# A change to a kernel

A Trainium2 kernel in raw Bass. Each change is traced through the code before it is run; then its result is given, and at the end why.

## The inputs

From the reference program:

~~~python
D_MODEL = 1024
BATCH = 1
SEQ = 1024
DEPTH = 1
MLA_HEADS = 8
QK_NOPE = 64
QK_ROPE = 32
V_HEAD = 64
Q_LORA = 256
KV_LORA = 128
ROPE_THETA = 10000.0
Q_BLOCK = 128
MLA_WIDTH = MLA_HEADS * V_HEAD
RWKV_HEADS = 8
RWKV_HEAD = 64
RWKV_WIDTH = RWKV_HEADS * RWKV_HEAD
DECAY_LORA = 64
A_LORA = 64
GATE_LORA = 128
GN_EPS = 64e-5
N_BRANCHES = 2
MIX_WIDTH = MLA_WIDTH + RWKV_WIDTH
FFN_HIDDEN = 2816
CONV_WIDTH = 3
NORM_EPS = 1e-6
MLA_COLS = Q_LORA + KV_LORA + QK_ROPE
RWKV_COLS = 3 * RWKV_WIDTH + A_LORA + 2 * DECAY_LORA + 2 * GATE_LORA
GATE_COLS = N_BRANCHES * D_MODEL
IN_COLS = MLA_COLS + RWKV_COLS + GATE_COLS
GLA_HEADS = 4
GLA_DK = 64
GLA_DV = 128
GLA_QK_WIDTH = GLA_HEADS * GLA_DK
GLA_WIDTH = GLA_HEADS * GLA_DV
GATE_RANK = 16
GATE_NORMALIZER = 16.0
CHUNK = 64
CONV_WIDTH_2 = D_MODEL // 2
CONV_GROUPS = 8
CONV_K = 3
MIX_WIDTH_2 = GLA_WIDTH + CONV_WIDTH_2
D_FF = int(math.ceil(8 * D_MODEL / 3 / 256) * 256)
COL_Q = GLA_QK_WIDTH
COL_K = GLA_QK_WIDTH
def setup_inputs(seed=0):
    out = dict(first_inputs(seed))
    for name, value in second_inputs(seed + 1).items():
        if name != "x":
            out[name + "_2"] = value
    return out
def setup_inputs(seed=0):
    import zlib
    import numpy as np
    out = dict(_drawn_inputs(seed))
    spreads = {}
    factors = {'q_a_norm_g': 8.0,
     'kv_a_norm_g': 8.0,
     'qn_norm_g': 8.0,
     'qr_norm_g': 8.0,
     'kn_norm_g': 8.0,
     'kr_norm_g': 8.0,
     'w2': 57.617,
     'ln_x_b': 14.53,
     'ffn_conv_b': 4.086,
     'b_gate_2': 8.0,
     'gla_norm_g_2': 24.45,
     'norm2_g_2': 5.06,
     'norm_f_g_2': 8.028,
     'a0': 6.959,
     'k_k': 5.621,
     'k_a': 5.123,
     'ln_x_g': 5.934,
     'norm_ffn_g': 2.739}
    for name, (base, spread) in spreads.items():
        noise = np.random.default_rng([zlib.crc32(name.encode()), seed]).standard_normal(out[name].shape)
        drawn = base * np.exp(spread * noise) if base else spread * noise
        out[name] = __import__('jax').numpy.asarray(drawn.astype(out[name].dtype))
    for name, factor in factors.items():
        out[name] = (out[name] * factor).astype(out[name].dtype)
    return out
~~~

## The kernel

This version passes the check below. Parts that the changes do not touch are left out, as marked.

~~~python
from contextlib import ExitStack
import math
import numpy as np
import concourse.bass as bass
from concourse import mybir
F32 = mybir.dt.float32
FR = mybir.dt.float32r
I32 = mybir.dt.int32
ACT = mybir.ActivationFunctionType
ALU = mybir.AluOpType
AX = mybir.AxisListType
P = 128
S = 1024
D = 1024
NT = S // P
# ... lines 16 to 18 left out
GN_EPS = 64e-5
# ... lines 20 to 26 left out
def const_table():
# ... lines 28 to 31 left out
    one, two = (r // 16) == (g // 16), (r // 32) == (g // 32)
# ... lines 33 to 51 left out
class Plan:
    def __init__(self, nc, ctx):
        self.nc, self.ctx = nc, ctx
        self.sems, self.value, self.frees, self.place, self.before, self.ends = {}, {}, {}, {}, {}, {}
# ... lines 56 to 65 left out
    def at(self, name, *key):
        if self.counting:
            return None, 1
        name, key = self.same.get((name, key), (name, key))
        return self.sems[name], self.value[name, key]
    def end(self, *label):
        if self.counting:
            return None, 1
        name, key = self.ends[label]
        return self.at(name, *key)
    def dma(self, name, *key):
        return self.mark(name, key, 16)
# ... lines 78 to 98 left out
    def wait_ge(self, sem, value):
        if sem is not None and self.seen.get(id(sem), 0) < value:
            self.seen[id(sem)] = value
            self.e.wait_ge(sem, value)
    def sig(self, name, *key, frees=None):
        self.now = (name, key)
        if frees is not None and self.plan.counting:
            self.plan.frees.setdefault(frees, []).append(self.now)
        return self.plan.mark(name, key, 1)
# ... lines 108 to 111 left out
class Count:
# ... lines 113 to 115 left out
    reciprocal = tensor_copy = memset = dma_start = then_inc = wait_ge = matmul
def interleave(*gens):
    gens = list(gens)
    while gens:
        for g in list(gens):
            try:
                next(g)
            except StopIteration:
                gens.remove(g)
# ... lines 125 to 162 left out
def v3(ap, k):
    return ap.rearrange("p (a b) -> p a b", a=k)
def bc(ap, k):
    return ap.unsqueeze(1).broadcast_to([P, k, ap.shape[1]])
def bl(ap, k):
    return ap.unsqueeze(2).broadcast_to([P, ap.shape[1], k])
def program(nc, a, out):
    ctx = ExitStack()
    with ctx:
        plan = Plan(nc, ctx)
        at, end, dma = plan.at, plan.end, plan.dma
# ... lines 174 to 182 left out
        X = region(ctx, "X", 8192)
# ... lines 184 to 192 left out
        SM, OTB = region(ctx, "SM", 1024), region(ctx, "OTB", 512)
        TCR = region(ctx, "TCR", 256, FR)
        room = ExitStack()
        HT, AR, EX = [region(room, n, w) for n, w in (("HT", 8192), ("AR", 22528), ("EX", 4096))]
# ... lines 197 to 233 left out
        ps = ctx.enter_context(nc.psum_tensor("ps", [P, 8, 512], F32))
# ... lines 235 to 246 left out
        def sm(i, n):
            return SM[:, i:i + n]
# ... lines 249 to 269 left out
        def bank(*key):
            return plan.place.get(key, BANKS[0])[1]
# ... lines 272 to 294 left out
        def tt(e, o, x, y, op):
            return e.e.tensor_tensor(o, x, y, op)
        def ts(e, o, x, s1, s2, o1, o2):
            if s2 is None:
                return e.e.tensor_scalar(o, x, s1, None, o1)
            return e.e.tensor_scalar(o, x, s1, s2, o1, o2)
# ... lines 301 to 721 left out
        def shift_ae(ae):
            mla_over(ae)
            for ft in range(16):
# ... lines 725 to 734 left out
                ae.e.activation(U1[s][0:n, :], RAW[s][0:n, 1:1025], ACT.Copy,
                                scale=C0[0:n, ft:ft + 1]).then_inc(*ae.sig("ae_rw", "u1", ft))
# ... lines 737 to 804 left out
        rw_d, o_d, oa_d, g_d, gl_d = a["rw_d"], a["o_d"], a["oa_d"], a["g_d"], a["gl_d"]
        RN, RN3 = sm(300, 64), v3(sm(300, 64), 8)
        BS3, CT3 = v3(sm(364, 64), 8), v3(sm(428, 128), 8)
# ... lines 808 to 836 left out
        def prep_ae(ae):
            ae.wait_ge(*at("ve_rw", "rn", NT - 1))
            ae.e.activation(RN, RN, ACT.Sqrt).then_inc(*ae.sig("ae_rw", "rn"))
# ... lines 840 to 845 left out
            ae.e.activation(GG, GG, ACT.Exp, scale=-EH).then_inc(*ae.sig("ae_rw", "gg"))
            ae.close("prep", "ae")
            gates_ae(ae, *GATES_AT[NT - 1])
        def prep_ve(ve):
            ve.wait_ge(*at("ae_rw", "ul", 15))
            ve.wait_ge(*at("pe_rw", "proj", 15, 1))
            ve.wait_ge(*at("dma_rows", "all"))
            ve.wait_ge(*at("ve_rw", "u", 15))
            ve.wait_ge(*at("ae_rw", "rn"))
            ts(ve, RN, RN, 1e-12, None, ALU.max, None).then_inc(*ve.sig("ve_rw", "rnmax"))
            ve.wait_ge(*at("ve_rw", "rnmax"))
            ve.e.reciprocal(RN, RN).then_inc(*ve.sig("ve_rw", "rninv"))
            ve.wait_ge(*at("ve_rw", "rninv"))
            ts(ve, RN, RN, -1.0, None, ALU.mult, None).then_inc(*ve.sig("ve_rw", "rnneg"))
            ve.wait_ge(*at("ve_rw", "rnneg"))
            for t in range(NT):
                aa, k2, kkn, bb, sgf, sgb, tm = WB[t % 2]
                if t >= 2:
                    ve.wait_ge(*at(f"dma_st{t % 2}", t - 2))
                    ve.wait_ge(*at("ve_rw", "bonus", t - 2))
# ... lines 866 to 873 left out
                tt(ve, v3(kkn, 8), v3(kkn, 8), bl(RN3[:, t, :], 64), ALU.mult).then_inc(*ve.sig("ve_rw", "kkn", t))
# ... lines 875 to 885 left out
                red(ve, BS3[:, t, :], v3(tm, 8)).then_inc(*ve.sig("ve_rw", "bonus", t))
# ... lines 887 to 921 left out
        def prep_over(e):
            for g in ("pe", "ve", "ae"):
                e.wait_ge(*end("prep", g))
# ... lines 925 to 940 left out
        def att_steps(scores, transp, pv, load, later=lambda i: None, pieces=lambda *what: None):
            load(-1)
            for _ in range(LEAD - 2):
                yield
            for c in range(4):
                pieces("k", 0, c)
            yield
            for c in range(2):
                pieces("q", 0, c)
            yield
            for i in range(66):
                if i < 64:
                    load(i)
                    for kind, ahead, c in PIECES[i % 8]:
                        n = (i // 8 if kind == "k" else i // 8 * 2) + ahead
                        if n < (8 if kind == "k" else 16):
                            pieces(kind, n, c)
                    scores(i)
                if 1 <= i <= 64:
                    transp(i - 1)
                yield
                if i < 64:
                    later(i)
                    yield
                if i % 2 and i >= 3:
                    pv((i - 3) // 2)
                    yield
        def skip(*_):
# ... lines 969 to 972 left out
        def piece_of(kind, n, c):
# ... lines 974 to 979 stand in the diff
                if u >= 2:
# ... lines 981 to 1005 left out
            return att_steps(skip, skip, skip, load)
        def att_pe(pe):
            def scores(i):
# ... lines 1009 to 1012 left out
                at_ = 256 * (i % 2) + 128 * (i % 4 // 2)
                qh, ql = [x[:, at_:at_ + P] for x in QPART[i // 4 % 2]]
# ... lines 1015 to 1028 left out
            def pv(m):
# ... lines 1030 to 1033 left out
                for j in range(8):
                    for y, cols_ in enumerate(ROWS):
# ... lines 1036 to 1048 stand in the diff
                ve.wait_ge(*at("pe_att", "sc", i))
# ... lines 1050 to 1056 stand in the diff
                ae.wait_ge(*at(f"dma_{kind}{n % 2}", n))
                cp(ae, hi, raw).then_inc(*ae.sig("ae_att", kind, n, c))
            def later(i):
# ... lines 1060 to 1063 left out
                ae.e.activation(APB[i % 2], ps[:, b:b + 2, :].rearrange("p a b -> p (a b)"), ACT.Exp,
                                bias=sm(264 + i % 4, 1), scale=SCALE,
                                accum_out=sm(272 + i % 4, 1)).then_inc(*ae.sig("ae_att", "p", i, frees=("sc", i)))
# ... lines 1067 to 1083 left out
            return att_steps(skip, transp, pv, skip, later=later, pieces=pieces)
        def att_ge(ge):
# ... lines 1086 to 1100 left out
        def scan_memory(d):
            left = [[r, 0] for r in ([AR[:, 0:14336], EX], [X, AR[:, 16384:22528], W])[d]]
# ... lines 1103 to 1116 left out
            c.E = [part(512) for _ in range(3)]
            c.Rt, c.Kt, c.Bt, c.At = c.E[0], c.E[1], part(512), part(512)
            c.D1, c.D2, c.D4 = [pair(2) for _ in range(3)]
            c.r, c.k2, c.kkn, c.bb, c.sg = [part(512) for _ in range(5)]
            c.vb = [part(512) for _ in range(2)]
            c.An, c.G1, c.G2 = [heads(256) for _ in range(3)]
# ... lines 1123 to 1125 left out
            c.H2, c.T, c.V2 = [heads(256) for _ in range(3)]
# ... lines 1127 to 1131 left out
            first = CONST.index("SU" if d == 0 else "SL") * P
            c.mask2 = CS[:, first:first + 256]
# ... lines 1134 to 1140 stand in the diff
            return v3(ps[:, b, 0:n], 4)
        def two(b):
# ... lines 1143 to 1150 left out
        def scan_sp(sp, d):
            c = SC[d]
            def load(i):
                t = tile_of(d, i)
                for dst, j in ((c.sg, 5 + d), (c.r, 0), (c.k2, 1), (c.kkn, 3)):
                    sp.e.dma_start(dst, rw_d[t, j]).then_inc(*dma(f"dma_ld{d}", i, j))
                sp.e.dma_start(c.bb, rw_d[t, 4]).then_inc(*dma(f"dma_ld{d}", i))
                if i >= 2:
                    sp.wait_ge(*at(f"pe_s{d}", "S", i - 2, 1))
                sp.e.dma_start(c.vb[i % 2], rw_d[t, 2]).then_inc(*dma(f"dma_v{d}{i % 2}", i))
            for i in range(8):
# ... lines 1162 to 1166 left out
                if i < 7:
                    sp.wait_ge(*at(f"ve_s{d}", "T", i, 2))
# ... lines 1169 to 1173 left out
                sp.wait_ge(*at(f"ve_s{d}", "om", i))
                sp.e.dma_start(o_d[d, tile_of(d, i)], c.OB).then_inc(*dma(f"dma_o{d}", i))
        def scan_pe(pe, d):
# ... lines 1177 to 1214 left out
            for i in range(8):
                v_ = c.vb[i % 2]
                for n, x_ in enumerate((c.At, c.Rt, c.Bt, c.Kt)):
# ... lines 1218 to 1220 left out
                    if n < 2:
                        pe.wait_ge(*at(VEs, "AR"[n], i))
# ... lines 1223 to 1228 left out
                for u in range(2):
                    b = take(pe, PEs, "An", i, u, n=2, banks=MAIN)
                    pe.wait_ge(*at(VEs, "T", i, 2))
                    for q in range(2):
                        p = 2 * u + q
                        for n in range(2):
                            for js in ROWS:
                                for j, rows in enumerate(ROWS):
                                    at_, bt = c.ART[rows, p, 0, js], c.BT[rows, p, js]
# ... lines 1238 to 1360 left out
        def scan_ve(ve, d):
# ... lines 1362 to 1401 left out
            for i in range(8):
# ... lines 1403 to 1413 left out
                for u in range(2):
# ... lines 1415 to 1468 left out
                    tt(ve, st, st, bl(g, 64), ALU.mult).then_inc(*ve.sig(VEs, "S", i, u))
# ... lines 1470 to 1472 left out
        def scan_ae(ae, d):
# ... lines 1474 to 1478 left out
            def exps(i):
                b = bank(PEs, "tc", i)
                ae.wait_ge(*at(VEs, "tc", i))
                ae.e.activation(c.E[2], c.E[2], ACT.Exp, scale=-EH).then_inc(*ae.sig(AEs, "e2", i))
                ae.e.activation(c.E[0], ps[:, b, :], ACT.Exp, scale=-EH).then_inc(*ae.sig(AEs, "e0", i))
                if i:
                    ae.wait_ge(*at(PEs, "M", i - 1, 1, 3))
                ae.e.activation(c.KT.rearrange("p a b -> p (a b)"), ps[:, b, :], ACT.Exp, scale=EH).then_inc(
# ... lines 1487 to 1489 left out
            for i in range(8):
# ... lines 1491 to 1496 left out
                for u in range(2):
# ... lines 1498 to 1502 left out
                    if i:
                        ae.wait_ge(*at(VEs, "vr", i - 1))
# ... lines 1505 to 1537 left out
        def scan_ge(ge, d):
            c, PEs, VEs, AEs, GEs = SC[d], f"pe_s{d}", f"ve_s{d}", f"ae_s{d}", f"ge_s{d}"
# ... lines 1540 to 1567 left out
                        yield
            squares(7)
# ... lines 1570 to 1580 stand in the diff
        OBR, OBL = (EX[:, 2048:4096], AR[:, 12288:14336]), (OBL0, OBL1)
        OBH = (XF[:, 0:2048], XF[:, 2048:4096])
        TORD = (3, 4, 2, 5, 1, 6, 0, 7)
        WBH = [XF[:, 4096 + 512 * t:4608 + 512 * t] for t in TORD]
        WBR, WBL = [[z[:, 512 * n:512 * n + 512] for n in range(8)] for z in (W, WL)]
        WFIRST = AR[:, 14336:15360]
        GS = [UL[2], UL[3]]
        TY = [W1[:, 512 * i:512 * i + 512] for i in range(4)]
# ... lines 1589 to 1594 stand in the diff
            return z[t // 4][:, 512 * (t % 4):512 * (t % 4) + 512]
        def by_feature(z):
            return z.rearrange("p (t k n) -> p k t n", t=4, k=4)
        def outa_load(sp, n):
            if n >= 4:
                sp.wait_ge(*at("pe_mix", "a", 2 * (n - 4) + 1))
            sp.e.dma_start(WO[n % 4], a["w_o"][n][:, 0:512]).then_inc(*dma(f"dma_wo{n % 4}", n))
        def outa_gate(sp, i):
            if i >= 4:
                sp.wait_ge(*at("ve_mix", "a", i - 4))
            sp.e.dma_start(GT[i % 4], g_d[i // 2, i % 2]).then_inc(*dma(f"dma_gt{i % 4}", "a", i))
        def att_out_sp(sp):
            for g in ("pe", "ve", "ae"):
                sp.wait_ge(*end("att", g))
# ... lines 1609 to 1614 left out
            sp.e.dma_start(LB_, row(a["ln_x_b"])).then_inc(*dma("dma_ln", 1))
            sp.e.dma_start(G2[0], a["g2"][0:128, :]).then_inc(*dma("dma_ln", 2))
# ... lines 1617 to 1642 stand in the diff
                ae.wait_ge(*at("pe_mix", "a", 2 * (n - 4) + 1))
            cp(ae, WOH[n % 4], WO[n % 4]).then_inc(*ae.sig("ae_mix", "wh", n))
        def wo_lo(ge, n):
            ge.wait_ge(*at("ae_mix", "wh", n))
            tt(ge, WOL[n % 4], WO[n % 4], WOH[n % 4].bitcast(F32), ALU.subtract).then_inc(*ge.sig("ge_mix", "wl", n))
        def wo_first_ae(ae):
# ... lines 1649 to 1658 stand in the diff
                    outa_load(sp, n + 4)
                for h in range(2):
# ... lines 1661 to 1663 left out
        def outa_pe(pe):
            for n in range(8):
                wh, wl = v3(WOH[n % 4], 4), v3(WOL[n % 4], 4)
                for h in range(2):
                    b = take(pe, "outa", n, h)
                    pe.wait_ge(*at("ge_mix", "wl", n))
                    pe.wait_ge(*at("ge_mix", "ol", 3, 1))
                    for k in range(4):
                        mm(pe, ps[:, b, :], wh[:, k, :], OAH3[:, k, half(h)], k == 0, False)
                        mm(pe, ps[:, b, :], wh[:, k, :], OAL3[:, k, half(h)], False, False)
                        x = mm(pe, ps[:, b, :], wl[:, k, :], OAH3[:, k, half(h)], False, k == 3)
# ... lines 1675 to 1680 stand in the diff
                    ve.wait_ge(*at("pe_mix", "a", i))
                    ve.wait_ge(*at(f"dma_gt{i % 4}", "a", i))
# ... lines 1683 to 1689 stand in the diff
                yield from after_first(e)
            def att_then():
                yield from att(e)
# ... lines 1693 to 1702 stand in the diff
        def scans_done(e):
            for g in ("pe", "ve", "ae", "ge"):
                e.wait_ge(*end("scans", g))
        def stored(e, d):
            e.wait_ge(*at(f"dma_o{d}", 7))
        def by_turns(gn, outa):
            for n in range(8):
                next(gn)
                for _ in range(2 if n else 4):
                    next(outa, None)
        def gn_sp(sp):
            scans_done(sp)
# ... lines 1715 to 1723 stand in the diff
                        sp.e.dma_start(W[:, 512 * n:512 * n + 512], a["w_o"][n][:, 512:1024]).then_inc(*dma("dma_wob", n))
                yield
        def gn_pe(pe):
            for n, t in enumerate(TORD):
                for d in range(2):
                    b = take(pe, "gn", t, d)
                    pe.wait_ge(*at("dma_ln", "all"))
                    pe.wait_ge(*at("dma_gs", 1))
                    mm(pe, ps[:, b, :], GS[d][:, t * P:(t + 1) * P], G2[d], True, True).then_inc(*pe.sig("pe_mix", "g", t, d))
                yield
                b = take(pe, "gnT", t)
                pe.wait_ge(*at("ve_mix", "acc", t))
                for p in range(4):
                    x = tr(pe, ps[:, b, p * P:(p + 1) * P], ACC[n % 2][:, p * P:(p + 1) * P])
# ... lines 1738 to 1748 stand in the diff
                    tt(ve, ot, ot, LG, ALU.mult).then_inc(*ve.sig("ve_mix", "ng", t, d))
                    ve.wait_ge(*at("ve_mix", "ng", t, d))
                    ve.wait_ge(*at("ge_mix", "bon", t))
                    tt(ve, ot, ot, bon, ALU.add).then_inc(*ve.sig("ve_mix", "nb", t, d))
                    ve.wait_ge(*at("ve_mix", "nb", t, d))
                    ve.wait_ge(*at("pe_mix", "g", t, d))
                    if n >= 2:
                        ve.wait_ge(*at("pe_mix", "gT", TORD[n - 2]))
# ... lines 1757 to 1793 stand in the diff
                    made += 1
        def ob_lo(ge, t):
            ge.wait_ge(*at("ae_mix", "gT", t))
            tt(ge, of_tile(OBL, t), of_tile(OBR, t), of_tile(OBH, t).bitcast(F32), ALU.subtract).then_inc(*ge.sig("ge_mix", "ob", t))
        def wb_lo(ge, n):
# ... lines 1799 to 1814 stand in the diff
                    wo_lo(ge, n + 3)
            wb_lo(ge, 0)
            ob_lo(ge, TORD[6])
            for n in range(1, 5):
                wb_lo(ge, n)
            ob_lo(ge, TORD[7])
            for n in range(5, 8):
                wb_lo(ge, n)
        def outb_sp(sp):
            for h in range(2):
                for n in range(8):
                    if n >= 4:
                        sp.wait_ge(*at("ve_mix", "ty", h, n - 4))
                    elif h:
# ... lines 1829 to 1835 stand in the diff
                        sp.e.dma_start(WFIRST, todo[0][0]).then_inc(*dma("dma_wfirst", 0))
        def x_again(sp):
            sp.wait_ge(*at("pe_mix", "b", 1, 7))
            for t in range(NT):
                sp.e.dma_start(xt(t), a["x"][t * P:(t + 1) * P, :]).then_inc(*dma(f"dma_x{t}", "again"))
        def outb_pe(pe, gn):
            for h in range(2):
                for n in range(8):
                    if h == 0 and n == 2:
                        next(gn)
                    wh, wl, oh, ol = v3(WBH[n], 4), v3(WBL[n], 4), by_feature(OBH[h]), by_feature(OBL[h])
                    b = take(pe, "outb", h, n)
                    o = v3(ps[:, b, :], 4)
                    pe.wait_ge(*at("ge_mix", "bl", n))
                    pe.wait_ge(*at("ae_mix", "gT", 7 if h else 0))
# ... lines 1851 to 1853 left out
                    pe.wait_ge(*at("ge_mix", "ob", 7 if h else 0))
                    for k in range(4):
                        x = mm(pe, o, wh[:, k, :], ol[:, k], False, k == 3)
                    x.then_inc(*pe.sig("pe_mix", "b", h, n))
            pe.close("mix", "pe")
# ... lines 1859 to 1872 stand in the diff
                    ve.wait_ge(*at("ae_mix", "hi", h, n))
                    tt(ve, ML3[:, n, hs], mix(n, hs), HL3[:, n, hs].bitcast(F32),
                       ALU.subtract).then_inc(*ve.sig("ve_mix", "lo", h, n))
            ve.close("mix", "ve")
# ... lines 1877 to 1883 stand in the diff
            ae.close("mix", "ae")
        def mix_over(e):
            for g in ("pe", "ve", "ae"):
                e.wait_ge(*end("mix", g))
# ... lines 1888 to 1909 left out
        class Split:
            def __init__(self, one):
                self.one_of, self.made, self.used = one, 0, 0
            def one(self):
                if self.made < len(todo):
                    self.one_of(self.made)
                    self.made += 1
            def take(self):
                if self.made == self.used:
                    self.one()
                self.used += 1
# ... lines 1921 to 1927 stand in the diff
                self.made, self.used = self.made + n, self.used + n
        def weights_sp(sp, lo, hi):
            for i in range(lo, hi):
                if 1 <= i < 5:
                    sp.wait_ge(*at("pe_mix", "b", 1, 2 * i - 1))
# ... lines 1933 to 1935 left out
        def split_ae(ae):
            def one(i):
                ae.wait_ge(*(loaded_w("split", i) if i else at("dma_wfirst", 0)))
                if i - first["tok2"] in (0, 1):
                    ae.wait_ge(*at("pe_f1", "dn", 69 if i == first["tok2"] else 75))
                elif i >= 2:
                    ae.wait_ge(*at("pe_split", i - 2))
                cp(ae, whi(i), whole(i)).then_inc(*ae.sig("ae_split", i))
            return Split(one)
        def split_ve(ve):
            def one(i):
                ve.wait_ge(*at("ae_split", i))
                tt(ve, wlo(i), whole(i), whi(i).bitcast(F32), ALU.subtract).then_inc(
                    *ve.sig("ve_split", i, frees=("w", "split", i) if i else None))
            return Split(one)
        def split_pe(pe):
            return Split(skip)
        NTMP = [W1[:, 0:1024], W1[:, 1024:2048]]
        NTT = [v3(OTB, 4), v3(sm(512, 512), 4)]
# ... lines 1955 to 1964 left out
        def norm_ve(ve, nm, gain, over, kept=False):
            def rows(t):
                ss = sm(t, 1)
                ve.wait_ge(*at("ae_" + nm, "sq", t))
                ts(ve, ss, ss, 1.0 / D, EPS, ALU.mult, ALU.add).then_inc(*ve.sig("ve_" + nm, "ms", t))
                ve.wait_ge(*at("ae_" + nm, "rms", t))
                ve.e.reciprocal(ss, ss).then_inc(*ve.sig("ve_" + nm, "rs", t))
                ve.wait_ge(*at("ve_" + nm, "rs", t))
                ts(ve, NTMP[t % 2], xt(t), ss, None, ALU.mult, None).then_inc(*ve.sig("ve_" + nm, "xs", t))
# ... lines 1974 to 1994 left out
        def norm_ae(ae, nm, row_ready, over, kept=False):
            def rows(t):
# ... lines 1997 to 2004 left out
                ae.e.activation(ss, ss, ACT.Sqrt).then_inc(*ae.sig("ae_" + nm, "rms", t))
# ... lines 2006 to 2044 left out
        def feat_pe(pe, sp, nm, key, h_ready, ncol=P, step=8, banks=BANKS, final=False):
# ... lines 2046 to 2063 left out
        def tok_pe(pe, sp, bk, nm, nk, ncols, ah3, al3, a_ready, evac, from_norm=False, banks=MAIN, also=None):
# ... lines 2065 to 2099 left out
        def tok_steps(sp, bk, nk, ncols, evac, from_norm=False):
# ... lines 2101 to 2191 left out
        def ffn_ge(ge, f_, start_label):
# ... lines 2193 to 2218 left out
            def hidden(f):
# ... lines 2220 to 2228 left out
                x, y, _ = pair(k)
# ... lines 2230 to 2290 left out
        QLOADS = sorted([(0 if k < 8 else k - 8, "11", k) for k in range(11)] + [(Q12_AT[k], "12", k) for k in range(11)]
# ... lines 2292 to 2305 left out
        def down_slot(f_, n):
            at_ = first[f_] % 2
# ... lines 2308 to 2385 left out
        def ffn_sp(sp, f_, then):
            i0, nm = first[f_], "f" + f_
            weights_sp(sp, i0, i0 + 44)
            def weight(m):
                _, q, k = QLOADS[m]
# ... lines 2391 to 2429 left out
        def ffn_pe(pe, sp, bk, f_, h_ready, then, start_label):
# ... lines 2431 to 2481 left out
            early = tuple(plan.place[nm, t, x, h] for x in range(2) for t in range(2) for h in range(2))
# ... lines 2483 to 3032 left out
        def gla_ae(ae):
            x_over(ae)
            for t in range(NT):
# ... lines 3036 to 3065 left out
                ae.e.activation(RS2[:, 4 * t:4 * t + 4], RS2[:, 4 * t:4 * t + 4], ACT.Sqrt).then_inc(*ae.sig("ae_gla", "rms", t))
                yield
        def gla_ve(ve):
            x_over(ve)
            ve.e.memset(SG, 0.0).then_inc(*ve.sig("ve_gla", "SG0"))
            for t in range(NT):
# ... lines 3072 to 3120 left out
                ts(ve, rs, rs, 1.0 / 128, EPS, ALU.mult, ALU.add).then_inc(*ve.sig("ve_gla", "ms", t))
                ve.wait_ge(*at("ae_gla", "rms", t))
                ve.e.reciprocal(rs, rs).then_inc(*ve.sig("ve_gla", "rs", t))
                ve.wait_ge(*at("ve_gla", "rs", t))
                tt(ve, v3(og, 4), v3(og, 4), bl(rs, 128), ALU.mult).then_inc(*ve.sig("ve_gla", "on", t))
# ... lines 3126 to 3129 left out
        def gla_over(e):
            for g in ("pe", "ve", "ae", "ge"):
                e.wait_ge(*end("gla", g))
# ... lines 3133 to 3148 left out
        def cat_ae(ae, h):
            ae.wait_ge(*end("gla", "pe"))
# ... lines 3151 to 3155 left out
        def cat_ve(ve, h):
            ve.wait_ge(*end("gla", "pe"))
# ... lines 3158 to 3178 left out
        def last_ae(ae):
            def rows(t, x):
                if x == 0:
# ... lines 3182 to 3188 left out
                    ae.e.activation(ss, ss, ACT.Sqrt).then_inc(*ae.sig("ae_last", "rms", t))
            return lambda bk: last_steps(bk, rows)
        def last_ve(ve):
            def rows(t, x):
                ss = sm(940 + t, 1)
                if x == 0:
                    ve.wait_ge(*at("ae_last", "sq", t))
                    ts(ve, ss, ss, 1.0 / D, EPS, ALU.mult, ALU.add).then_inc(*ve.sig("ve_last", "ms", t))
                    ve.wait_ge(*at("ae_last", "rms", t))
                    ve.e.reciprocal(ss, ss).then_inc(*ve.sig("ve_last", "rs", t))
# ... lines 3199 to 3203 left out
        def ffn_half_over(e, f_):
            for g in ("pe", "ve", "ae"):
                e.wait_ge(*end("half" + f_, g))
# ... lines 3207 to 3215 left out
        def tensor_program(pe):
            bk, sp, outa = Back(), split_pe(pe), outa_pe(pe)
            norm1_pe(pe)
# ... lines 3219 to 3225 stand in the diff
            bk.start(norm_pe(pe, "nf", SIDE))
            tok_pe(pe, sp, bk, "merge", 8, 2, HL3, ML3, lambda tg: at("ve_mix", "lo", tg, 7), note_rows(bk))
# ... lines 3228 to 3233 left out
            for _ in range(4):
                next(conv)
            interleave(gla_pe(pe), conv)
# ... lines 3237 to 3241 left out
            ffn_pe(pe, sp, bk, "2", lambda h: normed("n2", h), skip, "n2")
        def vector_program(ve):
            bk, sp, outa = Back(), split_ve(ve), outa_ve(ve)
            norm1_ve(ve)
            mla_ve(ve)
# ... lines 3247 to 3255 stand in the diff
            tok_steps(sp, bk, 8, 2, add_rows(ve, bk, "merge", lambda t: at(f"dma_x{t}", "again")))
# ... lines 3257 to 3261 left out
            interleave(gla_ve(ve), conv_ve(ve, sp))
# ... lines 3263 to 3269 left out
        def scalar_program(ae):
            bk, sp = Back(), split_ae(ae)
            norm1_ae(ae)
            mla_ae(ae)
# ... lines 3274 to 3282 stand in the diff
            tok_steps(sp, bk, 8, 2, note_rows(bk))
# ... lines 3284 to 3289 left out
            interleave(gla_ae(ae), conv_ae(ae, sp))
# ... lines 3291 to 3297 left out
        def gpsimd_program(ge):
            mla_ge(ge)
            mla_over(ge)
# ... lines 3301 to 3307 stand in the diff
            rows_away(ge, "nf", "merge")
# ... lines 3309 to 3316 left out
        def sync_program(sp):
            outa = outa_sp(sp)
            first_loads(sp)
# ... lines 3320 to 3326 stand in the diff
                if n >= 2:
                    for _ in range(2 if n > 2 else 4):
                        next(outa)
            for _ in outa:
# ... lines 3331 to 3339 left out
            ffn_sp(sp, "2", skip)
# ... lines 3341 to 3349 left out
        def _(e):
            tensor_program(Eng(plan, e, "pe"))
        @block.vector
        def _(e):
            vector_program(Eng(plan, e, "ve"))
        @block.scalar
        def _(e):
            scalar_program(Eng(plan, e, "ae"))
        @block.gpsimd
        def _(e):
            gpsimd_program(Eng(plan, e, "ge"))
        @block.sync
        def _(e):
            sync_program(Eng(plan, e, "sp"))
def kernel(**inputs):
# ... lines 3365 to 3410 left out
    a["oa_d"] = nc.dram_tensor("oa_d", [512, 1024], F32, kind="Internal").ap()
# ... lines 3412 to 3415 left out
    a["g_d"] = nc.dram_tensor("g_d", [16, 2, P, 512], F32, kind="Internal").ap()
    a["rw_d"] = nc.dram_tensor("rw_d", [8, 7, P, 512], F32, kind="Internal").ap()
    a["gl_d"] = nc.dram_tensor("gl_d", [2, P, 1024], F32, kind="Internal").ap()
    a["o_d"] = nc.dram_tensor("o_d", [2, 8, P, 512], F32, kind="Internal").ap()
# ... lines 3420 to 3423 left out
~~~

## The check

Each version is built for the chip and then run in the instruction-level simulator with its race detector on. The run must end, and the outputs must be finite and agree with the reference within bounds. A version can fail by a data race, a semaphore race, a deadlock, NaN or inf, wrong values, a read of memory that it has not written, or a refusal by the build. The simulator fills memory that was never written with NaN and refuses most reads of bytes that still belong to an earlier tile.

## Change 1, to the kernel above

~~~diff
--- before.py
+++ after.py
@@ -974,6 +974,8 @@
             raw, (hi, lo) = (KRAW[n % 2], KPART[n % 2]) if kind == "k" else (QRAW[n % 2], QPART[n % 2])
             sl = slice(256 * c, 256 * c + 256)
             return raw[:, sl], hi[:, sl], lo[:, sl]
+        def att_turns(e):
+            return att_steps(skip, skip, skip, skip)
         def att_sp(sp):
             def queries(u):
                 h, g = divmod(u, 2)
@@ -1036,13 +1038,15 @@
                         x = mm(pe, ps[cols_, b, 0:P], AVH[h % 2][:, j, :], apt(2 * m + y)[:, j * P:(j + 1) * P], j == 0, j == 7)
                 x.then_inc(*pe.sig("pe_att", "pv", m))
             return att_steps(scores, transp, pv, skip)
-        def att_ve(ve):
+        def att_scale_ve(ve):
             def scale(i):
                 rs = sm(272 + i % 4, 1)
                 ve.wait_ge(*at("ae_att", "p", i))
                 ve.e.reciprocal(rs, rs).then_inc(*ve.sig("ve_att", "inv", i))
                 ve.wait_ge(*at("ve_att", "inv", i))
                 ts(ve, APB[i % 2], APB[i % 2], rs, None, ALU.mult, None).then_inc(*ve.sig("ve_att", "p", i))
+            return att_steps(skip, scale, skip, skip)
+        def att_ve(ve):
             def scores(i):
                 m, nb = sm(256 + i % 4, 1), sm(264 + i % 4, 1)
                 b = bank("sc", i)
@@ -1050,7 +1054,7 @@
                 red(ve, m, ps[:, b:b + 2, :].rearrange("p a b -> p (a b)"), ALU.max).then_inc(*ve.sig("ve_att", "max", i))
                 ve.wait_ge(*at("ve_att", "max", i))
                 ts(ve, nb, m, -SCALE, None, ALU.mult, None).then_inc(*ve.sig("ve_att", "nmax", i))
-            return att_steps(scores, skip, skip, skip, later=scale)
+            return att_steps(scores, skip, skip, skip)
         def att_ae(ae):
             def pieces(kind, n, c):
                 raw, hi, _ = piece_of(kind, n, c)
@@ -1134,7 +1138,7 @@
             c.dN, c.dT, c.g1, c.g2 = [cst[n] for n in (("DL", "DU", "G1L", "G2L") if d == 0 else ("DU", "DL", "G1U", "G2U"))]
             return c
         SC = [scan_memory(d) for d in range(2)]
-        MU, VR = sm(620, 128), sm(748, 128)
+        MU, VR, VRE = sm(620, 128), sm(748, 128), sm(876, 32)
         def tile_of(d, i):
             return i if d == 0 else 7 - i
         def hv(b, n=512):
@@ -1570,11 +1574,13 @@
         LG, LB_ = W1[:, 0:512], W1[:, 512:1024]
         G2 = [W1[:, 1024:1536], W1[:, 1536:2048]]
         GT = [AR[:, 10240 + 512 * i:10752 + 512 * i] for i in range(4)]
+        GTB = [HT[:, 512 * i:512 * i + 512] for i in range(4)]
         WO = [AR[:, 8192 + 512 * i:8704 + 512 * i] for i in range(4)]
         WOL = [WS[:, 512 * i:512 * i + 512] for i in range(4)]
         WOH = [HL[:, 4096 + 512 * i:4608 + 512 * i] for i in range(4)]
         OAT3, OAL3, OAH3 = v3(HT[:, 0:4096], 4), v3(HH[:, 0:4096], 4), v3(HH[:, 4096:8192], 4)
         OF = [X[:, 0:4096], X[:, 4096:8192]]
+        OFE = EX[:, 3072:4096], AR[:, 13312:14336]
         VV = AR[:, 0:4096]
         SQT = AR[:, 6144:8192]
         BON, ACC = [SQT[:, 0:512], SQT[:, 1536:2048]], [SQT[:, 512:1024], SQT[:, 1024:1536]]
@@ -1589,6 +1595,8 @@
         def mix(k, n):
             o = AR[:, 16384 + 1024 * k:17408 + 1024 * k] if k < 6 else EX[:, 1024 * (k - 6):1024 * (k - 5)]
             return o[:, n]
+        def of(d, t):
+            return OFE[t - 3][:, 512 * d:512 * d + 512] if t in (3, 4) else OF[d][:, t * 512:(t + 1) * 512]
         def half(h):
             return slice(512 * h, 512 * h + 512)
         def of_tile(z, t):
@@ -1617,26 +1625,40 @@
             sp.e.dma_start(G2[1], a["g2"][128:256, :]).then_inc(*dma("dma_ln", "all"))
             yield
         def att_out_ae(ae):
+            for _ in range(8):
+                yield
             for k in range(4):
                 for h in range(2):
                     ae.wait_ge(*at("dma_oat", 0))
                     cp(ae, OAH3[:, k, half(h)], OAT3[:, k, half(h)]).then_inc(*ae.sig("ae_mix", "oh", k, h))
                     yield
+                    yield
         def att_out_ge(ge):
+            for _ in range(9):
+                yield
             for k in range(4):
                 for h in range(2):
                     ge.wait_ge(*at("ae_mix", "oh", k, h))
                     tt(ge, OAL3[:, k, half(h)], OAT3[:, k, half(h)], OAH3[:, k, half(h)].bitcast(F32),
                        ALU.subtract).then_inc(*ge.sig("ge_mix", "ol", k, h))
                     yield
+                    yield
         def wo_first_sp(sp):
             for g in ("pe", "ve", "ae", "ge"):
                 sp.wait_ge(*end("scan0", g))
             for n in range(4):
                 outa_load(sp, n)
+            for t in TORD[:2]:
+                for d in range(2):
+                    sp.wait_ge(*at(f"dma_o{d}", tile_of(d, t)))
+                gn_load(sp, t)
             for i in range(4):
                 outa_gate(sp, i)
             yield
+        def gn_load(sp, t):
+            for d in range(2):
+                sp.e.dma_start(of(d, t), o_d[d, t]).then_inc(*dma(f"dma_of{t}", d))
+            sp.e.dma_start(VV[:, t * 512:(t + 1) * 512], rw_d[t, 2]).then_inc(*dma(f"dma_of{t}", "all"))
         def wo_hi(ae, n):
             ae.wait_ge(*at(f"dma_wo{n % 4}", n))
             if n >= 4:
@@ -1649,10 +1671,27 @@
             for n in range(4):
                 yield
                 wo_hi(ae, n)
+            yield
+            ae.wait_ge(*at("ve_mix", "var1", 1))
+            ae.e.activation(VRE, VRE, ACT.Sqrt).then_inc(*ae.sig("ae_mix", "std1"))
         def wo_first_ge(ge):
             for n in range(4):
                 yield
                 wo_lo(ge, n)
+            yield
+            for g in ("pe", "ve", "ae"):
+                ge.wait_ge(*end("scan0", g))
+            bonus(ge, 0)
+        def bonus(ge, n):
+            t, bon = TORD[n], BON[n % 2]
+            ge.wait_ge(*at(f"dma_of{t}", "all"))
+            ge.wait_ge(*at("dma_ln", "all"))
+            if n >= 2:
+                ge.wait_ge(*at("ve_mix", "acc", TORD[n - 2]))
+            tt(ge, v3(bon, 8), v3(VV[:, t * 512:(t + 1) * 512], 8), bl(BS3[:, t, :], 64),
+               ALU.mult).then_inc(*ge.sig("ge_mix", "bon0", t))
+            ge.wait_ge(*at("ge_mix", "bon0", t))
+            tt(ge, bon, bon, LB_, ALU.add).then_inc(*ge.sig("ge_mix", "bon", t))
         def outa_sp(sp):
             for n in range(8):
                 if n + 4 < 8:
@@ -1675,6 +1714,7 @@
                     x.then_inc(*pe.sig("pe_mix", "a", 2 * n + h))
                     yield
         def outa_ve(ve):
+            scans_done(ve)
             for n in range(8):
                 for h in range(2):
                     i = 2 * n + h
@@ -1683,7 +1723,7 @@
                     tt(ve, mix(n, half(h)), GT[i % 4], ps[:, bank("outa", n, h), :],
                        ALU.mult).then_inc(*ve.sig("ve_mix", "a", i, frees=("outa", n, h)))
                     yield
-        def scans(e, scan, att, after_att, after_first):
+        def scans(e, scan, between, att, after_att, after_first):
             def first_scan():
                 yield from scan(e, 0)
                 e.close("scan0", e.name)
@@ -1693,10 +1733,12 @@
                 e.close("att", e.name)
                 yield from after_att(e)
             s0, s1, at_ = first_scan(), scan(e, 1), att_then()
+            mid = between(e)
             for _ in range(7):
                 next(s0)
+                next(mid)
                 next(at_)
-            interleave(s0, s1, at_)
+            interleave(s0, mid, s1, at_)
             e.close("scans", e.name)
         def nothing(e):
             return iter(())
@@ -1715,9 +1757,8 @@
             for n_, t in enumerate(TORD):
                 if t in (0, 7):
                     stored(sp, int(t == 0))
-                for d in range(2):
-                    sp.e.dma_start(OF[d][:, t * 512:(t + 1) * 512], o_d[d, t]).then_inc(*dma(f"dma_of{t}", d))
-                sp.e.dma_start(VV[:, t * 512:(t + 1) * 512], rw_d[t, 2]).then_inc(*dma(f"dma_of{t}", "all"))
+                if n_ >= 2:
+                    gn_load(sp, t)
                 if n_ == 5:
                     stored(sp, 1)
                     for n in range(8):
@@ -1738,11 +1779,16 @@
                 x.then_inc(*pe.sig("pe_mix", "gT", t))
             yield
         def gn_ve(ve):
-            ve.wait_ge(*at("ve_mix", "var"))
+            for d in range(2):
+                ve.wait_ge(*at(f"ve_s{d}", "vr", 7))
+            ts(ve, VR, VR, 1.0 / 64, GN_EPS, ALU.mult, ALU.add).then_inc(*ve.sig("ve_mix", "var0"))
             for n, t in enumerate(TORD):
                 bon, acc = BON[n % 2], ACC[n % 2]
+                if n == 1:
+                    ve.wait_ge(*at("ae_mix", "std"))
+                    ve.e.reciprocal(VR, VR).then_inc(*ve.sig("ve_mix", "var"))
                 for d in range(2):
-                    ot = OF[d][:, t * 512:(t + 1) * 512]
+                    ot = of(d, t)
                     ve.wait_ge(*at(f"dma_of{t}", "all"))
                     ve.wait_ge(*at("dma_ln", "all"))
                     ve.wait_ge(*at("ae_mix", "n", t, d))
@@ -1757,37 +1803,47 @@
                     tt(ve, ot if d else acc, ot, ps[:, bank("gn", t, d), :], ALU.mult).then_inc(
                         *ve.sig("ve_mix", "gated", t, d, frees=("gn", t, d)))
                 ve.wait_ge(*at("ve_mix", "gated", t, 1))
-                tt(ve, acc, acc, OF[1][:, t * 512:(t + 1) * 512], ALU.add).then_inc(*ve.sig("ve_mix", "acc", t))
+                tt(ve, acc, acc, of(1, t), ALU.add).then_inc(*ve.sig("ve_mix", "acc", t))
                 yield
             yield
-        def var_ve(ve):
-            ts(ve, VR, VR, 1.0 / 64, GN_EPS, ALU.mult, ALU.add).then_inc(*ve.sig("ve_mix", "var0"))
-            ve.wait_ge(*at("ae_mix", "std"))
-            ve.e.reciprocal(VR, VR).then_inc(*ve.sig("ve_mix", "var"))
-        def var_ae(ae):
-            ae.wait_ge(*at("ve_mix", "var0"))
-            ae.e.activation(VR, VR, ACT.Sqrt).then_inc(*ae.sig("ae_mix", "std"))
+        def var_first_ve(ve):
+            yield
+            yield
+            ve.wait_ge(*at("ve_s1", "vr", tile_of(1, TORD[0])))
+            for d in range(2):
+                z = d * 64 + 24
+                ts(ve, VRE[:, 16 * d:16 * d + 16], VR[:, z:z + 16], 1.0 / 64, GN_EPS, ALU.mult, ALU.add).then_inc(
+                    *ve.sig("ve_mix", "var1", d))
+            for _ in range(4):
+                yield
+            ve.wait_ge(*at("ae_mix", "std1"))
+            ve.e.reciprocal(VRE, VRE).then_inc(*ve.sig("ve_mix", "var2"))
         def gn_ae(ae):
             def scaled(t):
                 for d in range(2):
+                    early = t in TORD[:2]
                     ae.wait_ge(*at(f"dma_of{t}", "all"))
-                    ae.wait_ge(*at("ve_mix", "var"))
+                    ae.wait_ge(*at("ve_mix", "var2" if early else "var"))
                     for h in range(8):
-                        o, v = OF[d][:, t * 512 + 64 * h:t * 512 + 64 * h + 64], d * 64 + t * 8 + h
-                        x = ae.e.activation(o, o, ACT.Copy, scale=VR[:, v:v + 1])
+                        o, v = of(d, t)[:, 64 * h:64 * h + 64], d * 64 + t * 8 + h
+                        w = VRE[:, 16 * d + 8 * (t - 3) + h:][:, 0:1] if early else VR[:, v:v + 1]
+                        x = ae.e.activation(o, o, ACT.Copy, scale=w)
                     x.then_inc(*ae.sig("ae_mix", "n", t, d))
-            stored(ae, 0)
             made = 0
             scaled(TORD[0])
+            ae.wait_ge(*at("ve_mix", "var0"))
+            ae.e.activation(VR, VR, ACT.Sqrt).then_inc(*ae.sig("ae_mix", "std"))
             scaled(TORD[1])
+            scans_done(ae)
+            stored(ae, 0)
             for n, t in enumerate(TORD):
+                if n + 2 < NT:
+                    scaled(TORD[n + 2])
+                if n < 4:
+                    wo_hi(ae, n + 4)
                 ae.wait_ge(*at("pe_mix", "gT", t))
                 cp(ae, of_tile(OBH, t), ps[:, bank("gnT", t), :]).then_inc(*ae.sig("ae_mix", "gh", t))
                 cp(ae, of_tile(OBR, t), ps[:, bank("gnT", t), :]).then_inc(*ae.sig("ae_mix", "gT", t, frees=("gnT", t)))
-                if n < 4:
-                    wo_hi(ae, n + 4)
-                if n + 2 < NT:
-                    scaled(TORD[n + 2])
                 while made < (0, 0, 0, 0, 0, 0, 5, 8)[n]:
                     ae.wait_ge(*at("dma_wob", 7))
                     cp(ae, WBH[made], WBR[made]).then_inc(*ae.sig("ae_mix", "bh", made))
@@ -1799,16 +1855,9 @@
             ge.wait_ge(*at("ae_mix", "bh", n))
             tt(ge, WBL[n], WBR[n], WBH[n].bitcast(F32), ALU.subtract).then_inc(*ge.sig("ge_mix", "bl", n))
         def gn_ge(ge):
-            for n, t in enumerate(TORD):
-                bon = BON[n % 2]
-                ge.wait_ge(*at(f"dma_of{t}", "all"))
-                ge.wait_ge(*at("dma_ln", "all"))
-                if n >= 2:
-                    ge.wait_ge(*at("ve_mix", "acc", TORD[n - 2]))
-                tt(ge, v3(bon, 8), v3(VV[:, t * 512:(t + 1) * 512], 8), bl(BS3[:, t, :], 64),
-                   ALU.mult).then_inc(*ge.sig("ge_mix", "bon0", t))
-                ge.wait_ge(*at("ge_mix", "bon0", t))
-                tt(ge, bon, bon, LB_, ALU.add).then_inc(*ge.sig("ge_mix", "bon", t))
+            for n in range(NT):
+                if n:
+                    bonus(ge, n)
                 if n >= 2:
                     ob_lo(ge, TORD[n - 2])
                 if 1 <= n < 5:
@@ -1829,7 +1878,8 @@
                         sp.wait_ge(*at("ve_mix", "ty", 0, n + 4))
                     else:
                         sp.wait_ge(*at("ve_mix", "a", 12 + n))
-                    sp.e.dma_start(GT[n % 4], g_d[8 + n, h]).then_inc(*dma(f"dma_gt{n % 4}", "b", h, n))
+                        sp.wait_ge(*at("pe_mix", "a", 15))
+                    sp.e.dma_start(GTB[n % 4], g_d[8 + n, h]).then_inc(*dma(f"dma_gt{n % 4}", "b", h, n))
                     if h == 0 and n == 3:
                         sp.wait_ge(*at("ve_mix", "acc", TORD[-1]))
                         sp.wait_ge(*at("ae_mix", "gT", TORD[-1]))
@@ -1859,14 +1909,14 @@
         def outb_ve(ve, sp):
             for h in range(2):
                 for n in range(8):
-                    if h and n == 4:
+                    if h and n in (4, 6):
                         sp.one()
                     hs, ty = half(h), TY[n % 4]
                     ve.wait_ge(*at("pe_mix", "b", h, n))
                     ve.wait_ge(*at(f"dma_gt{n % 4}", "b", h, n))
                     if n >= 4 or h:
                         ve.wait_ge(*at("ve_mix", "sum", *((h, n - 4) if n >= 4 else (0, n + 4))))
-                    tt(ve, ty, GT[n % 4], ps[:, bank("outb", h, n), :], ALU.mult).then_inc(
+                    tt(ve, ty, GTB[n % 4], ps[:, bank("outb", h, n), :], ALU.mult).then_inc(
                         *ve.sig("ve_mix", "ty", h, n, frees=("outb", h, n)))
                     ve.wait_ge(*at("ve_mix", "ty", h, n))
                     tt(ve, mix(n, hs), mix(n, hs), ty, ALU.add).then_inc(*ve.sig("ve_mix", "sum", h, n))
@@ -1877,7 +1927,7 @@
         def outb_ae(ae, sp):
             for h in range(2):
                 for n in range(8):
-                    if h and n == 4:
+                    if h and n in (4, 6):
                         sp.one()
                     ae.wait_ge(*at("ve_mix", "sum", h, n))
                     cp(ae, HL3[:, n, half(h)], mix(n, half(h))).then_inc(*ae.sig("ae_mix", "hi", h, n))
@@ -1921,7 +1971,8 @@
                 return self.used - 1
             def next(self):
                 i = self.take()
-                self.one()
+                if i or self.made < 2:
+                    self.one()
                 return i
             def skip(self, n):
                 assert self.made == self.used
@@ -3219,7 +3270,7 @@
             mla_pe(pe)
             shift_pe(pe)
             prep_pe(pe)
-            scans(pe, scan_pe, att_pe, nothing, nothing)
+            scans(pe, scan_pe, att_turns, att_pe, nothing, nothing)
             gn = gn_pe(pe)
             by_turns(gn, outa)
             outb_pe(pe, gn)
@@ -3247,9 +3298,7 @@
             shift_ve(ve)
             prep_ve(ve)
             prep_over(ve)
-            scans(ve, scan_ve, att_ve, nothing, nothing)
-            scans_done(ve)
-            var_ve(ve)
+            scans(ve, scan_ve, att_scale_ve, att_ve, nothing, var_first_ve)
             by_turns(gn_ve(ve), outa)
             outb_ve(ve, sp)
             bk.start(norm_ve(ve, "nf", pc["g_ffn"], mix_over, kept=True))
@@ -3274,9 +3323,7 @@
             shift_ae(ae)
             prep_ae(ae)
             prep_over(ae)
-            scans(ae, scan_ae, att_ae, att_out_ae, wo_first_ae)
-            scans_done(ae)
-            var_ae(ae)
+            scans(ae, scan_ae, att_turns, att_ae, att_out_ae, wo_first_ae)
             gn_ae(ae)
             outb_ae(ae, sp)
             bk.start(norm_ae(ae, "nf", lambda t: at("ve_merge", t, 1), mix_over, kept=True))
@@ -3301,7 +3348,7 @@
             shift_ge(ge)
             prep_ge(ge)
             prep_over(ge)
-            scans(ge, scan_ge, att_ge, att_out_ge, wo_first_ge)
+            scans(ge, scan_ge, att_turns, att_ge, att_out_ge, wo_first_ge)
             scans_done(ge)
             gn_ge(ge)
             ge.close("nf", "ge")
@@ -3320,7 +3367,7 @@
             mla_sp(sp)
             shift_sp(sp)
             prep_sp(sp)
-            scans(sp, scan_sp, att_sp, att_out_sp, wo_first_sp)
+            scans(sp, scan_sp, att_turns, att_sp, att_out_sp, wo_first_sp)
             gn = gn_sp(sp)
             for n in range(8):
                 next(gn)
~~~

### Trace

1. Hunks in order.
- `att_turns`: an empty `att_steps` generator.
- VE `scale` moves from `later` into `att_scale_ve`, in the `transp` slot, on APB, sm(272+) and `ve_att`.
- `VRE = sm(876, 32)`.
- `GTB = HT[:, 0:2048]`. OFE is EX[3072:4096] for t=3 and AR[13312:14336] for t=4, selected by `of(d, t)`.
- `att_out_ae` and `att_out_ge` get more yields.
- `wo_first_sp` waits on `dma_o{d}` and loads tiles 3 and 4 early. AE adds `std1`, GE adds `bonus(ge, 0)`.
- `scans_done(ve)` moves into `outa_ve`, and `scans` takes a `between` generator.
- `gn_sp` loads only n_>=2. `gn_ve` does var0 and var, with the reciprocal at n==1. `var_first_ve` makes var1 and var2.
- `gn_ae` is reordered, with `stored(ae, 0)` later. `gn_ge` skips bonus 0.
- `outb` gates move to GTB with a wait on `a` 15. Split makes one more piece, at n==6, and `next` is guarded.

2. Does the moved `scale` form a cycle? In trip i, VE runs `scale(i-1)` in `mid`, before `scores(i)`. It waits `ae_att p i-1`, which AE issued in `later(i-1)`, one trip earlier. PE `transp(i-1)` then needs `ve_att p i-1`, and that stands behind no VE wait of trip i except the scans'. First trip: i=1 gives scale(0). Middle: i=32 gives scale(31). Last: i=64 gives scale(63), and the generators still run i=65. Both have the same number of yields and `mid` is stepped before `at_`, so `close("att")` follows scale(63). The `i % 4` statistics and `APB[i % 2]` keep their distance, because trip i scales slot (i-1)%2 before AE's p i+1 reuses it. No cycle.

3. Early tiles: are the store indices right? A store is marked `dma("dma_o{d}", i)` for `tile_of(d, i)`. For t=3 the waits are d=0 i=3 and d=1 i=4. For t=4 they are d=0 i=4 and d=1 i=3. These match. Could SP wait on its own later store? Scan 1 trails scan 0 by seven steps, so i=4 of scan 1 is issued well before scan 0 ends, as far as the step counts are visible.

4. VRE indices. z = 64d+24 covers tiles 3 and 4, 16 columns. The reader uses 16d + 8(t-3) + h: d=1, t=4, h=7 gives 31, inside 32. VR ends at 748+128 = 876, where VRE begins, and VRE ends at 908, before sm(940). The d=1 half waits `ve_s1 vr 4`, which also covers i=3. For d=0, AE waits `ve_s0 vr i-1` in every trip, so VE's later scan waits lie after it. The chain is var1 (VE), std1 (AE), var2 (VE), scale (AE), each with its wait. VE issues var1 at its third step and waits std1 at its seventh. AE issues std1 at its sixth.

5. VR in full: VE waits `vr` 7 of both scans, then writes var0. AE waits var0 and takes Sqrt; VE waits `std` at n==1. AE's `scaled(TORD[2])` waits `var`. Does AE hold up VE there? Before n==1 VE needs acc of tile 3 and `a` 0 to 3. Those need n(3), bon(3) and wl 0 and 1, all issued earlier. VE passes.

6. The reordered AE loop: `scaled(n+2)` and `wo_hi(n+4)` now precede `gT n`.
- n=0: `wo_hi(4)` waits `a` 1, which PE issues before gT of tile 3.
- n=3: `wo_hi(7)` waits `a` 7, issued after gT of n=1.
- `scaled(TORD[7])` stands at n=5. SP's load comes in its trip 7, after outa turns whose gates wait about ve `a` 11. VE reaches that after acc n=4, which needs scaled n=4 (AE trip 2) and bonus 4. GE gets there after wo_lo(6) (AE trip 2). AE trip 5 is not needed. No loop closes.

7. Does GE's `bonus(ge, 0)` wait on `dma_ln` block attention? The load follows the end of attention on PE, VE and AE. If GE still had attention pieces behind this wait, it would hang. Attention has about 162+LEAD yields. The scan's count is left out. The added delay of 8 plus 16 yields in `att_out` fits an attention that ends well before scan 0, but does not prove it.

8. Buffers of the early tiles: scan 0 owned AR[0:14336] and EX. SP waits scan0 ends of pe, ve, ae and ge. Is the last store of scan 0, which reads `c.OB`, also finished? The new waits cover i=3 and 4, not 7, and `stored(ae, 0)` now follows the early scaling. If `c.OB` lay in EX[3072:4096], AR[13312:14336] or VV columns 1536 to 2560, loading there would write bytes that store 7 reads. The line that places OB is left out, as are parts of `scan_sp`. This is an open risk. The old position of `stored(ae, 0)`, ahead of OBR writes in EX[2048:4096], hints at the same region.

9. OFE reuse: OBR of tile 3 is EX[3584:4096], written after `pe_mix gT` 3, which follows acc 3 and so the last read of OFE. OBR of tile 2 comes later. OBR of tiles 6 and 7 overlaps the t=4 buffer, also later. OBH and WBH lie in XF. AE writes them after `scans_done(ae)`. `mix` writes wait for `scans_done(ve)` at the head of `outa_ve`. Before that wait `gn_ve` writes only ACC, OFE and VR.

10. GTB over OAT3: SP waits `pe_mix a` 15, which follows `ge_mix ol 3,1`, the last read of OAT3 by GE and, through `oh`, by AE. Reuse of each slot waits `ty`. Where OBL0 lies is left out.

11. Split: VE and AE make pieces 0 and 1. `next` returns 0 with made=2 and makes none, and the following call makes piece 2. PE makes two on its first `next`. All agree at used=1, made=2. Piece 1's load waits `b 1,1`, and VE at n=6 has passed `b 1,5`. The destinations are left out.

12. Operands: Sqrt over 32 fp32 SBUF columns, a [P,1] scale and a tensor_scalar on 16 columns are all legal. GpSimd touches only SBUF.

13. Weighing: no printed line closes a fault. The riskiest new access is the early DMA into OFE while scan 0's last store may still read OB. The scan0 end waits order the engines but not that DMA, so a data race is the main alternative, then a hang through `dma_ln`. The other new accesses have their waits. The forecast is a pass, held with moderate confidence.

Verdict before the run: it passes the check (chance of passing: 60 in 100).

### Result

The version passed the check. It also gave the right result on a Trainium2 chip.

## Why change 1 passed

A near version failed with a data race:

~~~text
RaceCondition: Single-core race (core 0)
READ(SM) without proper synchronization with prior op WRITE(SM) which is DVE instruction #1315, but this READ is only synchronized with DVE instructions through #1314.
Prior Instruction I-24077 : DVE TensorReduce wait:S[ge_s1]>=80 out=[dt.float32@SM_set+812:[[1024, 128], [1, 8]]] in=[dt.float32@X_set+7680:[[8192, 128], [64, 8], [1, 64]]] op=AluOpType.add axis=AxisListType.X  update:S[ve_s1]++1
[cut]
~~~

From that version to this one:

~~~diff
--- before.py
+++ after.py
@@ -1575,4 +1575,5 @@
         G2 = [W1[:, 1024:1536], W1[:, 1536:2048]]
         GT = [AR[:, 10240 + 512 * i:10752 + 512 * i] for i in range(4)]
+        GTB = [HT[:, 512 * i:512 * i + 512] for i in range(4)]
         WO = [AR[:, 8192 + 512 * i:8704 + 512 * i] for i in range(4)]
         WOL = [WS[:, 512 * i:512 * i + 512] for i in range(4)]
@@ -1779,4 +1780,6 @@
             yield
         def gn_ve(ve):
+            for d in range(2):
+                ve.wait_ge(*at(f"ve_s{d}", "vr", 7))
             ts(ve, VR, VR, 1.0 / 64, GN_EPS, ALU.mult, ALU.add).then_inc(*ve.sig("ve_mix", "var0"))
             for n, t in enumerate(TORD):
@@ -1876,5 +1879,6 @@
                     else:
                         sp.wait_ge(*at("ve_mix", "a", 12 + n))
-                    sp.e.dma_start(GT[n % 4], g_d[8 + n, h]).then_inc(*dma(f"dma_gt{n % 4}", "b", h, n))
+                        sp.wait_ge(*at("pe_mix", "a", 15))
+                    sp.e.dma_start(GTB[n % 4], g_d[8 + n, h]).then_inc(*dma(f"dma_gt{n % 4}", "b", h, n))
                     if h == 0 and n == 3:
                         sp.wait_ge(*at("ve_mix", "acc", TORD[-1]))
@@ -1913,5 +1917,5 @@
                     if n >= 4 or h:
                         ve.wait_ge(*at("ve_mix", "sum", *((h, n - 4) if n >= 4 else (0, n + 4))))
-                    tt(ve, ty, GT[n % 4], ps[:, bank("outb", h, n), :], ALU.mult).then_inc(
+                    tt(ve, ty, GTB[n % 4], ps[:, bank("outb", h, n), :], ALU.mult).then_inc(
                         *ve.sig("ve_mix", "ty", h, n, frees=("outb", h, n)))
                     ve.wait_ge(*at("ve_mix", "ty", h, n))
~~~

The easiest place to break was the first read of `VR` in `gn_ve`. In the kernel before the change, `scans_done(ve)` stood directly ahead of `var_ve`, so the `ve` end wait covered the last variance reduction. Now `scans_done(ve)` opens `outa_ve`, and `by_turns` calls `next(gn)` first. The `ts(ve, VR, VR, ...)` marked `var0` is therefore issued before that wait.

What keeps it right is `ve.wait_ge(*at(f"ve_s{d}", "vr", 7))` for both `d`. The near version lacks those two lines. Its message names a DVE TensorReduce writing SM+812 with eight outputs. `VR` starts at 748, so this is column 64: d=1, tile 0. By `tile_of(1, 7)`, that is the last trip of scan 1. The read was synchronized only through #1314, one short of #1315. The printed part does not name the reader; it is likely the `var0` operation.

The deciding rule is in the message: a read needs synchronization with the prior write. The Trainium skill's VectorE page agrees that order on the same engine is not enough: without a semaphore, a read after a write can be stale. The near version on a chip: not run. This version gave the right result on the chip.

The trace in hindsight. Step 5 quoted the deciding fact, "VE waits `vr` 7 of both scans", but never asked what would order the read without it. Step 13 then named the early DMA into OFE as riskiest, so the reasons reach the real risk only partly.

Two steps have false words. In step 4, "AE waits `ve_s0 vr i-1` in every trip": the wait is under `if i:`, so trips 1 to 7 only. In step 7, "The added delay of 8 plus 16 yields": eight of those 16 yields in `att_out_ae` stood there before, so the change adds 8 at the head and 8 between the pieces (9 and 8 in `att_out_ge`).

The pass settles for the checker the doubts of steps 7 and 8: no hang through `dma_ln`, and no race with scan 0's last store. Steps 3, 4, 7, 8, 10 and 11 leaned in part on left-out lines; the placement of `c.OB` in step 8 was a guess.

To carry over. When a wait for the end of a phase moves into a generator that is stepped later, list what the earlier-stepped generator reads and find a wait for each last write, even one by the same VectorE.
